# A change to a kernel

A Trainium2 kernel in raw Bass. Each change is traced through the code before it is run; then its result is given, and at the end why.

## The inputs

From the reference program:

~~~python
D_MODEL = 1024
BATCH = 1
SEQ = 256
DEPTH = 2
GRID_W = 64
CTX_LEN = 256
BLOCK = 128
EPS = 1e-6
ROPE_THETA = 10000.0
A_HEADS = 8
A_KV_HEADS = 2
A_HEAD_DIM = 128
A_Q = A_HEADS * A_HEAD_DIM
A_KV = A_KV_HEADS * A_HEAD_DIM
B_WIDTH = 512
B_CONV = 31
EVEN_IN = A_Q + 2 * A_KV + 2 * B_WIDTH
EVEN_OUT = A_Q + B_WIDTH
C_HEADS = 16
C_KV_HEADS = 2
C_HEAD_DIM = 64
C_WINDOW = 128
C_Q = C_HEADS * C_HEAD_DIM
C_KV = C_KV_HEADS * C_HEAD_DIM
D_INNER = 1024
D_HEAD_DIM = 64
D_HEADS = D_INNER // D_HEAD_DIM
D_STATE = 128
D_GROUPS = 2
D_CONV = 5
D_CHUNK = 128
D_XBC = D_INNER + 2 * D_GROUPS * D_STATE
ODD_CTX_LO = C_Q
ODD_CTX_HI = C_Q + 2 * C_KV + D_XBC + 2 * D_HEADS
ODD_IN = ODD_CTX_HI + D_INNER
ODD_OUT = C_Q + D_INNER
FFN_HIDDEN = -(-8 * D_MODEL // (3 * 256)) * 256
kernel_name = 'hybrid_prefix_diffusion_trunk'
~~~

The reference program's inputs, by name, type and shape:

~~~text
x: float32 [1, 256, 1024]
c: float32 [1, 1024]
ctx: float32 [1, 256, 1024]
c_ctx: float32 [1024]
mod_w: float32 [2, 1024, 6144]
mod_b: float32 [2, 6144]
norm1_g: float32 [2, 1024]
norm2_g: float32 [2, 1024]
ffn_w_in: float32 [2, 1024, 5632]
ffn_w_out: float32 [2, 2816, 1024]
ev_w_in: float32 [1, 1024, 2560]
ev_w_out: float32 [1, 1536, 1024]
ev_q_g: float32 [1, 128]
ev_k_g: float32 [1, 128]
ev_dw_w: float32 [1, 31, 512]
ev_dw_b: float32 [1, 512]
ev_cn_g: float32 [1, 512]
ev_cn_b: float32 [1, 512]
od_w_in: float32 [1, 1024, 3872]
od_w_out: float32 [1, 2048, 1024]
od_q_g: float32 [1, 64]
od_k_g: float32 [1, 64]
od_sink: float32 [1, 16]
od_conv_w: float32 [1, 5, 1536]
od_conv_b: float32 [1, 1536]
od_dt_bias: float32 [1, 2, 16]
od_A_log: float32 [1, 2, 16]
od_D: float32 [1, 16]
od_gnorm_g: float32 [1, 1024]
~~~

## The kernel

This version passes the check below. Parts that the changes do not touch are left out, as marked.

~~~python
import math
from contextlib import ExitStack
import numpy as np
import concourse.bass as bass
from concourse import mybir
F32 = mybir.dt.float32
F32R = mybir.dt.float32r
BF16 = mybir.dt.bfloat16
ALU = mybir.AluOpType
ACT = mybir.ActivationFunctionType
AX = mybir.AxisListType
P = 128
D = 1024
KD = D // P
# ... lines 15 to 17 left out
TT = T // P
LT = LAT // P
# ... lines 20 to 26 left out
C_HEADS, C_HD, C_WINDOW = 16, 64, 128
S_HEADS, S_HD, S_STATE, S_GROUPS, S_CONV = 16, 64, 128, 2, 5
S_INNER = S_HEADS * S_HD
# ... lines 30 to 92 left out
DWB, CNG, CNB, CVB, GNG, CVEC, AQG, AKG, CQG, CKG, CVW = 128, 132, 136, 140, 152, 160, 176, 177, 178, 179, 180
# ... lines 94 to 109 left out
def build_trunk(nc, a, out):
    with ExitStack() as ctx:
# ... lines 112 to 124 left out
        def view(name, shape, offset, dtype=F32):
            return nc.alloc_sbuf_tensor_at(name, [P] + list(shape), dtype, offset=offset)
        r_x, r_h, r_big = region(KD * T * 4), region(2 * KD * T * 4), region(2 * 12 * T * 4)
# ... lines 128 to 132 left out
        hid_hi = view("hid_hi", [12, T], r_big, F32R)
        hid_lo = view("hid_lo", [12, T], r_big + 12 * T * 4, F32R)
        mixC_hi = view("mixC_hi", [16, LAT], r_big, F32R)
        mixC_lo = view("mixC_lo", [16, LAT], r_big + 16 * LAT * 4, F32R)
# ... lines 137 to 147 left out
        qsc = view("qsc", [TT, 16], region(256))
        r_sm = region(192)
        sm, smC = view("sm", [3, 8], r_sm), view("smC", [3, 8, 2], r_sm)
# ... lines 151 to 153 left out
        ysum, epsc = small[:, 0:4], small[:, 4:5]
        DTB, ALOG, DSK, SINK = rows[:, 0:32], rows[:, 32:64], rows[:, 64:80], rows[:, 80:96]
        assert VEC_N == DWW + B_CONV * BT
        xin = view("xin", [TT, D], r_h)
        vrow = view("vrow", [3, P], r_big)
# ... lines 159 to 169 left out
        sgate = view("sgate", [BT, T], r_big)
        sqA = view("sqA", [2, 2, T], r_big + 8192)
        ptap = view("ptap", [T], r_big + 20480)
        ropeT = view("ropeT", [2, LAT], r_big + 32768 - 2048)
        V = view("V", [TT, A_KV * A_HD], r_big + 8 * T * 4)
        Y = view("Y", [BT, T], r_big + 20 * T * 4)
# ... lines 176 to 182 left out
        qrow = view("qrow", [P], r_big)
        krt = view("krt", [2 * P], r_big + 24576)
# ... lines 185 to 187 left out
        Vc = view("Vc", [TT, 2 * C_HD], r_misc + 14336)
# ... lines 189 to 192 left out
        dts = view("dts", [8, TT * 32], r_misc + 24576)
        dt_, da = dts[:, 6, :], dts[:, 7, :]
        XB = view("XB", [XBC_T, 2, LAT + S_CONV - 1], r_big)
        r_xc = r_big + 24960
        XC = view("XC", [10, T], r_xc)
        Cc = view("Cc", [S_GROUPS, LAT], r_xc + 10 * T * 4)
# ... lines 199 to 205 stand in the diff
        yN = view("yN", [KD, LAT], r_h + 20480)
        yrs = view("yrs", [LAT], r_h + 28672)
        yroot = view("yroot", [2, P], r_h + 29696)
        EX = view("EX", [14, 16], r_xc + 22528)
# ... lines 210 to 224 left out
        otile = view("otile", [LT, D], r_h)
# ... lines 226 to 228 left out
        acc = psum("acc", [P, 4, 512])
# ... lines 230 to 235 left out
        S = {}
        def s(name):
            if name not in S:
                S[name] = sem(name)
            return S[name]
# ... lines 241 to 253 left out
        C_Q = C_HEADS * C_HD
        C_X = C_Q + 4 * C_HD
# ... lines 256 to 261 left out
        for n, (_, src, col) in enumerate(blocksA):
# ... lines 263 to 271 left out
        for k, item in enumerate(ev_out_blocks[3:]):
# ... lines 273 to 275 left out
        def add_ffn(l):
            FF.append((len(stream), NW()))
            for half, nt in enumerate(HALF):
# ... lines 279 to 293 left out
        for n, (kind, src, col) in enumerate(blocksC):
# ... lines 295 to 306 left out
        from_w = view("from_w", [2, S_INNER], r_split + idle)
        SCALED = {(0, 0): from_w[:, 0, :], (1, 0): from_w[:, 1, :], (1, 1): XW[:, 0, :], (0, 1): XW[:, 1, :]}
        seg = view("seg", [4, 512], r_split + 16384 + idle)
        w_raw = [r for r, i in enumerate(stream) if i[0] == "w"]
        m_raw = [r for r, i in enumerate(stream) if i[0] == "mod"]
        w_index = {r: n for n, r in enumerate(w_raw)}
        m_index = {r: n for n, r in enumerate(m_raw)}
# ... lines 314 to 336 left out
        def _(sp):
            for t in range(0, TT, LT):
                src = (a["x"] if t < LT else a["ctx"])[0]
                sp.dma_start(xin[:, t:t + LT, :], src.rearrange("(t p) d -> p t d", p=P)).then_inc(s("x_loaded"), 16)
# ... lines 341 to 430 left out
            sp.wait_ge(s("out_stored"), 16 * 2 * LT)
# ... lines 432 to 462 left out
        RB = lambda q: (p5[:, :], p6, p7, pmod[:, :])[q % 4]
# ... lines 464 to 517 left out
        def _(act):
# ... lines 519 to 532 left out
            for f in range(1, KD, 2):
                act.wait_ge(s("xT_done"), f + 1)
                A(X[:, f, :], acc[:, f % 4, :], ACT.Copy).then_inc(s("xT_act"), 1)
# ... lines 536 to 545 left out
            def root(n, t):
                act.wait_ge(s("ss_mm"), KD * (n + 1))
                used = 32 * (t // P)
# ... lines 549 to 562 left out
            for f in range(KD):
                act.wait_ge(s("h_ready"), f + 1)
                A(Hhi[:, f, :], n_h0[:, f, :], ACT.Copy).then_inc(s("h_hi"), 1)
# ... lines 566 to 578 left out
            for n, (kind, _, _) in enumerate(blocksA):
# ... lines 580 to 597 left out
                if kind in ("k", "q"):
# ... lines 599 to 604 left out
                    A(QK[:, 2 * nk:2 * nk + 2, :], acc[:, lo:lo + 2, :], ACT.Copy,
                      scale=vec[:, g0:g0 + 1]).then_inc(read_act, 1)
                    nk += 1
                if nk == 2 and kind == "q":
                    act.wait_ge(s("aux_done"), 1)
                    A(krt[:, :], p5[:, 0:2 * P], ACT.Sqrt, scale=1.0 / A_HD, bias=epsc[:, 0:1]).then_inc(s("krt_ready"), 1)
            act.wait_ge(s("qrow_T"), 1)
            A(qsc[:, :, :], p5[:, 0:P].rearrange("p (t h) -> p t h", t=TT)[:, :, 0:16], ACT.Sqrt, scale=1.0 / A_HD,
              bias=epsc[:, 0:1]).then_inc(s("qsc_root"), 1)
            def attention(layer, units, O_hi, tile_units, pr, prT, nk_of, qcol, at_end, sink=None, between=None):
                n0 = layer * 32
                def out_hi(tile):
                    act.wait_ge(s("pv_done"), n0 + tile_units * (tile + 1))
                    w = tile_units * P if layer == 0 else LAT
                    A(O_hi[:, tile, 0:w], po[tile % 2][:, 0:w], ACT.Copy).then_inc(s("o_hi"), 1)
                def exp(u):
# ... lines 621 to 625 left out
                    A(pr[:, u % 3, c0 * P:T], sbank[u % 3][:, c0 * P:T], ACT.Exp, scale=qcol(u),
                      bias=sm[:, u % 3, 1:2], accum_out=sm[:, u % 3, 2:3]).then_inc(s("exp_done"), 1)
                    if sink is not None:
                        A(sm[:, u % 3, 3:4], sink(u), ACT.Exp, bias=sm[:, u % 3, 1:2]).then_inc(s("sink_done"), 1)
# ... lines 630 to 640 left out
            def copy_T(u, n, nk_of, prT):
# ... lines 642 to 645 left out
                A(prT[:, u % 2, 0:w], acc[:, 2 + u % 2, 0:w], ACT.Copy).then_inc(s("pT_copied"), 1)
# ... lines 647 to 656 left out
            def conv_activation():
                split(A_OUT + 1)
                for n, i in enumerate(CONV_ORDER):
# ... lines 660 to 663 left out
                    step(A(yz[:, i % 2, :], yc[:, i, :], ACT.Silu, scale=vec[:, CNG + i:CNG + i + 1],
                           bias=vec[:, CNB + i:CNB + i + 1]))
                    A(hid_hi[:, 8 + i, :], yz[:, i % 2, :], ACT.Copy).then_inc(s("mixA_hi"), 1)
# ... lines 667 to 680 left out
            def ffn(l, t):
                w = FF[l][1]
                for half, nt in enumerate(HALF):
# ... lines 684 to 688 left out
                    def up(w, q, it, pair, per, hcol):
                        split(w + q + 2, it)
                        act.wait_ge(read_dve, at(FFN_READS[l][2 * half]["dve"] + pair + 1, it, per))
                        A(hcol, f_h[:, :, 0:t], ACT.Copy).then_inc(s("hid_hi_done"), 1)
# ... lines 693 to 722 left out
            def xs_copy(k):
                act.wait_ge(s("xsT_done"), k + 1)
                A(xs_half(k), XS_BANK[k][:, :].rearrange("p (b n) -> p b n", b=2), ACT.Copy).then_inc(s("xs_act"), 1)
            for n, (kind, _, _) in enumerate(blocksC):
# ... lines 727 to 729 left out
                if n == 5:
                    act.wait_ge(s("dt_ready"), 1)
                    step(A(dts[:, 1, :], dts[:, 0, :], ACT.Abs))
                    step(A(dts[:, 1, :], dts[:, 1, :], ACT.Exp, scale=-1.0))
                    act.wait_ge(s("rows_loaded"), 64)
                    A(dts[:, 2, 0:32], ALOG, ACT.Exp).then_inc(s("spexp_ready"), 1)
# ... lines 736 to 746 left out
                if kind == "x":
# ... lines 748 to 750 left out
                    if j < 5:
                        for i in range(2):
                            ins = A(XB[:, 2 * j + i, :, 2:2 + LAT], acc[:, lo + i, :].rearrange("p (s t) -> p s t", s=2),
                                    ACT.Copy)
# ... lines 755 to 758 left out
                    else:
                        A(XB[:, 10:12, 0, 2:2 + LAT], acc[:, lo:lo + 2, 0:LAT], ACT.Copy).then_inc(read_act, 1)
                elif kind == "dt":
                    A(dtT[:, :], acc[:, lo, :], ACT.Copy).then_inc(read_act, 1)
                elif kind == "kv":
                    step(A(sqK, acc[:, lo, :].rearrange("p (s t) -> p s t", s=2), ACT.Square))
                    step(A(Kc[:, :], acc[:, lo, :], ACT.Copy, scale=vec[:, CKG:CKG + 1]))
                    A(vT[:, :], acc[:, lo + 1, :], ACT.Copy).then_inc(read_act, 1)
                elif kind == "q":
# ... lines 768 to 770 left out
                    A(Q[:, 2 * nq:2 * nq + 2, :], acc[:, lo:lo + 2, 0:LAT], ACT.Copy, scale=vec[:, CQG:CQG + 1])\
                        .then_inc(read_act, 1)
                    if nq == 0:
                        act.wait_ge(s("aux_done"), 6)
                        A(kroot, p5[:, :].rearrange("p (s t) -> p s t", s=2), ACT.Sqrt, scale=1.0 / C_HD, bias=epsc[:, 0:1])\
                            .then_inc(s("krt_ready"), 1)
                        act.wait_ge(s("vT_done"), 1)
                        A(Vc[:, :, :], pmod[:, :].rearrange("p (t n) -> p t n", t=TT), ACT.Copy).then_inc(s("v_ready"), 1)
                        act.wait_ge(s("da_ready"), 1)
                        step(A(dts[:, 1, 0:64], dts[:, 1, 0:64], ACT.Ln))
                        A(dts[:, 1, 0:64], dts[:, 1, 0:64], ACT.Copy, scale=-1.0).then_inc(s("lnd_ready"), 1)
                    if nq == 2:
# ... lines 783 to 785 left out
                        A(rowF[0:16, :], p5[0:16, :], ACT.Copy).then_inc(s("part_ready"), 1)
                        A(rowG[32:48, :], p5[32:48, :], ACT.Copy).then_inc(s("part_ready"), 1)
                        A(EX[:, :, :], pmod[:, 0:224].rearrange("p (n h) -> p n h", n=14), ACT.Exp)\
                            .then_inc(s("ex_ready"), 1)
                    if nq == 3:
                        act.wait_ge(s("rest_ready"), 2)
                        A(two(rowF[32:48, :]), restF, ACT.Copy).then_inc(s("part_ready"), 1)
                        A(two(rowG[0:16, :]), restG, ACT.Copy).then_inc(s("part_ready"), 1)
                    nq += 1
# ... lines 795 to 822 stand in the diff
            def gated_hi(p):
                if p == 0:
                    act.wait_ge(s("yrs_spread"), 1)
                    A(yrs[:, :], p5[:, 0:LAT], ACT.Copy).then_inc(s("yrs_ready"), 1)
                if 2 <= p <= 5:
                    for f in (2 * p - 4, 2 * p - 3):
                        act.wait_ge(s("yn_C"), f + 1)
                        A(mixC_hi[:, 8 + f, :], yN[:, f, :], ACT.Copy).then_inc(s("mixC_hi_done"), 1)
            def exp_pair(p):
# ... lines 832 to 835 left out
                for e in range(2):
                    h = 2 * tile + e
                    A(probC[:, p % 3, e, :], acc[:, 2 * ((p + 1) % 2) + e, :], ACT.Exp, scale=qsc[:, t, h:h + 1],
                      bias=smC[:, p % 3, 1, e:e + 1], accum_out=smC[:, p % 3, 2, e:e + 1]).then_inc(s("expC_done"), 1)
                act.wait_ge(s("skC_ready"), p + 1)
                A(smC[:, p % 3, 3, :], smC[:, p % 3, 7, :], ACT.Exp).then_inc(s("sinkC_done"), 1)
            def out_hi_C(tile):
                act.wait_ge(s("pvC_done"), 2 * tile + 2)
                A(mixC_hi[:, tile, :], p5[:, 0:LAT], ACT.Copy).then_inc(s("o_hi"), 1)
            exp_pair(0)
            for p in range(PAIRS):
# ... lines 847 to 851 left out
                A(probTC[:, p % 2, :, :], p67[:, :, :], ACT.Copy).then_inc(s("pTC_copied"), 1)
# ... lines 853 to 860 left out
            act.wait_ge(s("oT_done1"), 4 * LT)
            A(otile[:, 1, 512:1024], OUT_BANK[1][1][:, :], ACT.Copy).then_inc(s("out_ready1"), 1)
        @block.vector
        def _(dve):
# ... lines 865 to 867 left out
            V_.memset(epsc[:, :], EPS).then_inc(s("cvec_zero"), 1)
            V_.memset(cvec[:, :, :], 0.0).then_inc(s("cvec_zero"), 1)
            for f in range(0, KD, 2):
                if f == 4:
                    dve.wait_ge(s("vec_T"), 1)
                    V_.tensor_copy(vec[:, :], p7[:, 0:VEC_N]).then_inc(s("vec_ready"), 1)
                    step(V_.tensor_tensor(both_parts[0:4, :], cst("ident", 0, 2, 0, 4), cst("ident", 2, 4, 0, 4), ALU.add))
# ... lines 875 to 877 left out
            def mod_first(f0):
                b0 = MODB + f0
                for v in range(2):
                    src = pmod[:, 0:256].rearrange("p (b g c) -> p g b c", b=2, g=4)[:, :, :, v]
                    step(V_.tensor_tensor(mod[:, 0, f0:f0 + KD, v].rearrange("p (g b) -> p g b", g=4), src,
                                          vec[:, b0:b0 + KD].rearrange("p (g b) -> p g b", g=4), ALU.add))
            def first_scale():
# ... lines 885 to 888 left out
                for v in range(2):
                    step(V_.scalar_tensor_tensor(out=gain[:, 0, :, v], in0=mod[:, 0, SC1:SC1 + KD, v], scalar=1.0,
                                                 in1=vec[:, N1G:N1G + KD], op0=ALU.add, op1=ALU.mult))
# ... lines 892 to 909 left out
            def shifted_low():
                for f in range(KD):
                    dve.wait_ge(s("h2_hi"), f + 1)
                    for v in range(2):
                        cols = slice(v * LAT, (v + 1) * LAT)
                        ins = V_.scalar_tensor_tensor(out=Hlo[:, f, cols], in0=n_h0[:, f, cols],
                                                      scalar=mod[:, 0, SH1 + f, v:v + 1], in1=Hhi[:, f, cols].bitcast(F32),
                                                      op0=ALU.add, op1=ALU.subtract)
# ... lines 918 to 922 left out
            def mod_half(n):
                dve.wait_ge(s("modT_done"), n + 1)
                f0, b0 = (SC2, G2)[n - 5], MODB + 48 + (SC2, G2)[n - 5]
                for v in range(2):
                    src = pmod[:, 0:256].rearrange("p (b g c) -> p g b c", b=2, g=4)[:, :, :, v]
                    step(V_.tensor_tensor(mod[:, 1, f0:f0 + KD, v].rearrange("p (g b) -> p g b", g=4), src,
                                          vec[:, b0:b0 + KD].rearrange("p (g b) -> p g b", g=4), ALU.add))
                if n == 5:
                    for v in range(2):
                        step(V_.scalar_tensor_tensor(out=gain[:, 3, :, v], in0=mod[:, 1, SC2:SC2 + KD, v], scalar=1.0,
                                                     in1=vec[:, N2G + KD:N2G + 2 * KD], op0=ALU.add, op1=ALU.mult))
# ... lines 934 to 952 left out
            def inverse_root(n, t):
                used = 32 * (t // P)
                dve.wait_ge(s("rt_ready"), n + 1)
                V_.reciprocal(n_rs[0:used, :], n_rt[0:used, :]).then_inc(s("rs_ready"), 1)
# ... lines 957 to 982 left out
            V_.reciprocal(n_rs[:, :], n_rt[:, :]).then_inc(s("rs_ready"), 1)
# ... lines 984 to 1007 left out
            def rope(out2, rot, tmp, cos, sin):
                step(V_.tensor_tensor(tmp, rot, sin, ALU.mult))
                step(V_.tensor_tensor(out2, out2, cos, ALU.mult))
                V_.tensor_tensor(out2, out2, tmp, ALU.add).then_inc(s("rope_done"), 1)
# ... lines 1012 to 1056 left out
            for n in range(len(blocksA)):
# ... lines 1058 to 1073 left out
                if n == 7:
                    dve.wait_ge(s("krt_ready"), 1)
                    V_.reciprocal(krt[:, :], krt[:, :]).then_inc(s("kinv_ready"), 1)
# ... lines 1077 to 1085 left out
            dve.wait_ge(s("qsc_root"), 1)
            step(V_.reciprocal(qsc[:, :, :], qsc[:, :, :]))
            V_.tensor_scalar(qsc[:, :, :], qsc[:, :, :], A_HD ** -0.5, None, ALU.mult).then_inc(s("qsc_ready"), 1)
            dve.wait_ge(s("qsc_ready"), 1)
            def attention(layer, O_hi, O_lo, pr, nk_of, qcol, at_end, sink=None, between=None):
                n0 = 32 * layer
                def softmax_step(v, u):
# ... lines 1093 to 1117 left out
                    if u is not None:
                        step.need(inverse)
                        p_ = pr[:, u % 3, nk_of(u)[0] * P:T]
                        V_.tensor_scalar(p_, p_, sm[:, u % 3, 4:5], None, ALU.mult).then_inc(s("p_norm"), 1)
# ... lines 1122 to 1146 left out
            def conv_centre(u):
# ... lines 1148 to 1150 left out
                for i in {CONV_STATS + 3: (0, 1), CONV_STATS + 4: (2, 3)}.get(u, ()):
                    dve.wait_ge(s("mu_mm"), 1)
                    V_.scalar_tensor_tensor(out=yc[:, i, :], in0=pmod[:, :], scalar=-1.0 / B_WIDTH, in1=Y[:, i, :],
                                            op0=ALU.mult, op1=ALU.add).then_inc(s("yc_ready"), 1)
                if u == 31:
                    dve.wait_ge(s("lrt_ready"), 1)
                    V_.reciprocal(l_rt[:, 1, :], l_rt[:, 0, :]).then_inc(s("lrs_ready"), 1)
# ... lines 1158 to 1198 left out
            V_.tensor_tensor(stack[:, :], stack[:, :], cst("ident", 96, 128), ALU.add).then_inc(s("stack_ready"), 1)
# ... lines 1200 to 1203 left out
            def ffn(l, t):
                w = FF[l][1]
                hid = sum(HALF) // 2 * l
                for half, nt in enumerate(HALF):
# ... lines 1208 to 1240 left out
                    else:
                        for q in range(8):
# ... lines 1243 to 1250 left out
                            if l == 1 and q == 6:
                                dve.wait_ge(s("oT_done0"), 4 * LT)
# ... lines 1253 to 1257 left out
            def softplus():
# ... lines 1259 to 1271 left out
                by_tile = lambda x: x.rearrange("p (t h) -> p t h", t=TT)
                V_.scalar_tensor_tensor(out=by_tile(da), in0=by_tile(dt_), scalar=-1.0,
                                        in1=dts[:, 2, 0:32].unsqueeze(1).to_broadcast([P, TT, 32]), op0=ALU.mult,
                                        op1=ALU.mult).then_inc(s("da_ready"), 1)
            dt_of = lambda t, d: dts[:, 6, 32 * t + 16 * d:32 * t + 16 * d + 16]
            by_head = lambda x: x.rearrange("p b (h n) -> p b h n", n=S_HD)
            head_cols = lambda x: x.rearrange("p (b h) -> p b h", b=4).unsqueeze(3).to_broadcast([P, 4, 4, S_HD])
# ... lines 1279 to 1282 left out
            def btok_copy(k):
                dve.wait_ge(s("bT_done"), k + 1)
                t = XS_TILES[2 * k]
                V_.tensor_copy(Btok[:, t:t + 2, :], (p6, p5)[k][:, :].rearrange("p (t n) -> p t n", t=2))\
                    .then_inc(s("btok_ready"), 1)
            def xw(n):
                t = SRC[n][0]
                if n < 2:
                    dve.wait_ge(s("xs_act"), n + 1)
                    dve.wait_ge(s("xs_dve"), n + 1)
                else:
                    dve.wait_ge(s("xs_act"), 4)
                    dve.wait_ge(s("xs_dve"), 4)
                    dve.wait_ge(s("xw_used"), n - 1)
                V_.tensor_tensor(XW[:, n % 2, :].rearrange("p (b h n) -> p b h n", b=4, h=4), by_head(XS[t]),
                                 head_cols(DW[:, n, :]), ALU.mult).then_inc(s("xw_ready"), 1)
            def conv_pair(j):
                dve.wait_ge(read_act, C_READS[x_block(j)][1])
                dve.wait_ge(s("pads_C"), 2)
                for tap in range(S_CONV):
                    for i in (2 * j, 2 * j + 1):
                        o, src = conv_C(i)
                        if tap == 0:
                            ins = V_.tensor_scalar(o, src(0), cvw(0, i), vec[:, CVB + i:CVB + i + 1], ALU.mult, ALU.add)
                        else:
                            ins = V_.scalar_tensor_tensor(out=o, in0=src(tap), scalar=cvw(tap, i), in1=o, op0=ALU.mult,
                                                          op1=ALU.add)
# ... lines 1310 to 1316 left out
            for n, (kind, _, _) in enumerate(blocksC):
                if n:
                    split(w + n + 1)
                if n == 13:
# ... lines 1321 to 1327 left out
                    for i, (t, d, k) in enumerate(SRC):
# ... lines 1329 to 1331 left out
                if n == 14:
                    dve.wait_ge(s("qrow_T"), 2)
                    V_.tensor_copy(qsc[:, 0:LT, :], p6[:, 0:32].rearrange("p (t h) -> p t h", t=LT))\
                        .then_inc(s("qsc_copied"), 1)
                    xs_copy(2)
                    xs_copy(4)
                    xw(0)
                if n == 15:
                    xs_copy(6)
                    btok_copy(0)
                    xw(1)
                if n == 2:
                    mod_final(4)
                if n == 4:
                    dve.wait_ge(s("dtT_done"), 1)
                    dve.wait_ge(s("rows_loaded"), 64)
                    V_.tensor_tensor(dts[:, 0, :].rearrange("p (t h) -> p t h", t=TT),
                                     p7[:, 0:TT * 32].rearrange("p (t h) -> p t h", t=TT),
                                     DTB.unsqueeze(1).to_broadcast([P, TT, 32]), ALU.add).then_inc(s("dt_ready"), 1)
                if n == 7:
                    softplus()
                if n == 8:
# ... lines 1354 to 1357 left out
                    step(V_.reciprocal(kroot, kroot))
# ... lines 1359 to 1377 left out
                    dve.wait_ge(s("aux_done"), 7 + nq)
                    rope(Q[:, 2 * nq:2 * nq + 2, :], p6[:, :].rearrange("p (s t) -> p s t", s=2), ropeC, both(cst("cosC")),
                         both(cst("sinC")))
            dve.wait_ge(s("bT_done"), 2)
# ... lines 1382 to 1392 stand in the diff
                ins.then_inc(s("state_dve"), 1)
            def scaled(n):
                c, d = CHUNKS[n]
                dve.wait_ge(s("across_mm"), n + 1)
                V_.tensor_tensor(SCALED[c, d].rearrange("p (h n) -> p h n", n=S_HD),
                                 acc[:, 2 * (n % 2):2 * (n % 2) + 2, :].rearrange("p a (h n) -> p (a h) n", n=S_HD),
                                 EX[:, 10 + 2 * d + c, :].unsqueeze(2).to_broadcast([P, S_HEADS, S_HD]), ALU.mult)\
                    .then_inc(s("scaled_ready"), 1)
            def masked(k):
                b, c = SEG[k]
                dve.wait_ge(s("decay_ready"), 2 * k + 2)
                there, back = seg[:, 2 * k % 4, :], seg[:, (2 * k + 1) % 4, :]
                step(V_.tensor_tensor(there, there, back, ALU.add))
# ... lines 1406 to 1429 stand in the diff
                    f = 2 * b + i
                    y = XC[:, f, 0:LAT]
# ... lines 1432 to 1443 stand in the diff
                        dve.wait_ge(s("yrs_ready"), 1)
                    for f in (2 * p - 2, 2 * p - 1):
                        V_.scalar_tensor_tensor(out=yN[:, f, :], in0=XC[:, f, 0:LAT],
                                                scalar=vec[:, GNG + f:GNG + f + 1], in1=yrs[:, :], op0=ALU.mult,
# ... lines 1448 to 1453 left out
            def softmax_pairs(v, u):
# ... lines 1455 to 1459 left out
                if u is not None:
# ... lines 1461 to 1463 left out
                    summed = step.mark(V_.tensor_tensor(su[:, 6, :], su[:, 2, :], su[:, 3, :], ALU.add))
                if v is not None:
                    step.need(top)
                    top = step.mark(V_.tensor_tensor(sv[:, 5, :], sv[:, 0, :], qsc[:, t, heads2], ALU.mult))
                if u is not None:
                    step.need(summed)
                    inverse = step.mark(V_.reciprocal(su[:, 4, :], su[:, 6, :]))
                if v is not None:
# ... lines 1472 to 1475 left out
                    V_.scalar_tensor_tensor(out=sv[:, 7, :], in0=sv[:, 5, :], scalar=-1.0, in1=SINK[:, heads2],
                                            op0=ALU.mult, op1=ALU.add).then_inc(s("skC_ready"), 1)
# ... lines 1478 to 1486 left out
            dve.wait_ge(s("yrt_ready"), 1)
            V_.reciprocal(yroot[0:64, 1, :], yroot[0:64, 0, :]).then_inc(s("yrr_ready"), 1)
# ... lines 1489 to 1505 left out
            dve.wait_ge(s("oT_done1"), 4 * LT)
            V_.tensor_copy(otile[:, 0, 512:1024], OUT_BANK[1][0][:, :]).then_inc(s("out_ready0"), 1)
        @block.tensor
        def _(pe):
# ... lines 1510 to 1515 left out
            for f in range(KD):
# ... lines 1517 to 1523 left out
                for t in range(TT):
                    ins = T_(acc[:, f % 4, t * P:(t + 1) * P], xin[:, t, f * P:(f + 1) * P])
                ins.then_inc(s("xT_done"), 1)
            def mod_unit(m):
                n, k = m // KD, m % KD
                r = m_raw[m]
                pe.wait_ge(raw_loaded[r % RAW_SLOTS], 16 * (r // RAW_SLOTS + 1))
                if m == 0:
                    pe.wait_ge(s("cvec_ready"), 1)
                if k == 0 and n:
                    pe.wait_ge(s("mod_ready"), n)
                if k == 0 and n == 1:
                    pe.wait_ge(s("shift_ready"), 1)
                if n == 0:
                    if k == 4:
                        pe.wait_ge(s("mod_ready"), 1)
                    for kk in range(2 * (k % 4), 2 * (k % 4) + 2):
                        for g in range(4):
                            c0 = D * (kk % 2) + 256 * g
                            ins = mm(pmod[32 * g:32 * g + 32, 0:256], cvec[:, kk, :], raw[:, r % RAW_SLOTS, c0:c0 + 256],
                                     start=(kk == 0), stop=(kk == KD - 1))
                    ins.then_inc(mod_used, 1)
                    return
# ... lines 1547 to 1553 stand in the diff
                    for kk in range(2 * (k % 4), 2 * (k % 4) + 2):
                        for g in range(4):
                            c0 = D * (kk % 2) + 256 * g
                            ins = mm(pmod[32 * g:32 * g + 32, 0:256], cvec[:, kk, :], raw[:, r % RAW_SLOTS, c0:c0 + 256],
                                     start=(kk == 0), stop=(kk == KD - 1))
                else:
                    for g in range(4):
                        ins = mm(pmod[32 * g:32 * g + 32, :], cvec[:, k, :], raw[:, r % RAW_SLOTS, g * 512:(g + 1) * 512],
                                 start=(k == 0), stop=(k == KD - 1))
                ins.then_inc(mod_used, 1)
# ... lines 1564 to 1585 left out
            for f in range(KD):
                sum_square(0, f, T)
                if f in (1, 3, 5):
                    mod_unit(f // 2)
            mod_unit(3)
# ... lines 1591 to 1612 left out
            def first_ready(j):
                pe.wait_ge(s("h_lo"), j + 1)
                if j == 4:
                    for m in range(4, 7):
                        mod_unit(m)
# ... lines 1618 to 1629 left out
            def second_product(outs, hi, lo, rhs, upper):
                for m, o in enumerate(outs):
# ... lines 1632 to 1649 left out
            def paired_product(blocks, rhs, ready, enter):
                for j0 in (0, KD // 2):
                    for b, (outs, hi, lo, width) in enumerate(blocks):
                        enter(b, j0)
                        for j in range(j0, j0 + KD // 2):
                            ready(j)
                            xh, xl = rhs(j)
                            for m, o in enumerate(outs):
# ... lines 1658 to 1844 left out
            def out_block(l, n):
                w, kt, hi, lo, t, reads0, waits, norm = OUT[l]
                pair, part = OUT_ORDER[l][n]
                for sem_, count in waits.get(n, ()):
# ... lines 1849 to 1973 left out
            for n, (kind, _, _) in enumerate(blocksC):
# ... lines 1975 to 1984 left out
                elif kind == "dt":
                    part_ready(w + n, 1)
                    for k0 in range(0, KD, TT):
                        for part, xt in enumerate((Hhi, Hlo)):
                            for g in range(TT):
# ... lines 1990 to 2000 left out
                if n == 3:
                    pe.wait_ge(read_act, C_READS[2][1])
                    pe.wait_ge(s("stack_ready"), 1)
                    for t in range(TT):
# ... lines 2005 to 2010 left out
                if n == 8:
                    pe.wait_ge(s("mod_ready"), 5)
                    for t in range(TT):
                        ins = T_(pmod[:, t * P:(t + 1) * P], vT[:, t * P:(t + 1) * P])
                    ins.then_inc(s("vT_done"), 1)
                if n == 9:
# ... lines 2017 to 2020 left out
                    for n_, (c, d) in enumerate(ROWS):
# ... lines 2022 to 2026 left out
                    by_tile = dts[:, 7, :].rearrange("p (t d h) -> p t d h", t=TT, d=2)
                    for i, (tri, k, t0, t1, d, start, stop) in enumerate(CUM):
# ... lines 2029 to 2036 left out
                if n == 13:
                    pe.wait_ge(s("qrow_ready"), 2)
                    pe.wait_ge(s("rope_done"), 10)
                    for t in range(LT):
# ... lines 2041 to 2047 left out
                if n == 14:
# ... lines 2049 to 2054 left out
                    pe.wait_ge(s("qsc_copied"), 1)
# ... lines 2056 to 2067 left out
            def across(n):
                c, d = CHUNKS[n]
                for g in range(2):
                    ins = mm(acc[:, 2 * (n % 2) + g, :], Cc[:, g, c * P:(c + 1) * P], state[:, SEG_STATE[c, d], g, :],
                             start=True, stop=True)
                ins.then_inc(s("across_mm"), 1)
            def decays(q):
                (b, c), d = SEG[q // 2], q % 2
                if q >= 4:
                    pe.wait_ge(s("decay_ready"), q - 3)
                n = 2 * c + d
                mm(heads4(RB(q)), identB[:, :], maskB[:, 1 - d, :].unsqueeze(1).to_broadcast([P, 4, P]), start=True, stop=False)
                mm(heads4(RB(q)), rowG[0:80, n * P:(n + 1) * P], sel[0:80, 1, 4 * b:4 * b + 4].unsqueeze(2).to_broadcast([80, 4, P]),
                   start=False, stop=False)
                for h in range(4):
                    ins = mm(RB(q)[:, h * P:(h + 1) * P], sel[0:80, 0, 4 * b + h:4 * b + h + 1].to_broadcast([80, P]),
                             rowF[0:80, n * P:(n + 1) * P], start=False, stop=h == 3)
                ins.then_inc(s("seg_mm"), 1)
            def states(first, last):
                for n, (t, k, start, stop) in enumerate(((2, 0, 1, 0), (3, 0, 0, 1), (0, 1, 1, 1), (2, 2, 1, 0), (3, 2, 0, 1),
                                                         (1, 3, 1, 1))):
                    if not first <= n < last:
                        continue
                    pe.wait_ge(s("xw_ready"), n + 1)
                    for g in range(2):
# ... lines 2093 to 2107 stand in the diff
            states(5, 6)
            pe.wait_ge(s("state_act"), 4)
            across(0)
            pe.wait_ge(s("state_dve"), 2)
            across(1)
            pe.wait_ge(s("scaled_ready"), 1)
# ... lines 2114 to 2119 stand in the diff
                    pe.wait_ge(s("ysq_ready"), f + 1)
                    for g in range(LT):
# ... lines 2122 to 2139 stand in the diff
                        ins = mm(acc[:, b, i * LAT + c_ * P:i * LAT + (c_ + 1) * P],
# ... lines 2141 to 2148 stand in the diff
            def scores_pair(p):
                tile, t = p // 2, p % 2
                if p >= 2:
                    pe.wait_ge(s("expC_done"), 2 * p - 2)
# ... lines 2153 to 2161 left out
            def turn_pair(p):
# ... lines 2163 to 2165 left out
                for e in range(2):
                    for j in range(TT):
                        ins = T_(p67[:, e, j * P:(j + 1) * P], probC[:, p % 3, e, j * P:(j + 1) * P])
                ins.then_inc(s("pTC_done"), 1)
            def pv_pair(p):
# ... lines 2171 to 2174 left out
                for j in range(TT):
                    for e in range(2):
                        ins = mm(p5[64 * e:64 * e + 64, t * P:(t + 1) * P],
                                 Vc[:, j, tile // 4 * C_HD:(tile // 4 + 1) * C_HD], probTC[:, p % 2, e, j * P:(j + 1) * P],
                                 start=(j == 0), stop=(j == TT - 1))
                ins.then_inc(s("pvC_done"), 1)
# ... lines 2181 to 2193 stand in the diff
                        ins = mm(p5[:, g * P:(g + 1) * P], cst("spread", g * P, (g + 1) * P, 0, 64), yroot[0:64, 1, :],
                                 start=True, stop=True)
                    ins.then_inc(s("yrs_spread"), 1)
                turn_pair(p)
# ... lines 2198 to 2209 left out
SEG = [(b, c) for b in range(4) for c in range(2)]
# ... lines 2211 to 2224 left out
CONV_ORDER = (2, 3, 0, 1)
MOD_STEPS = {u: u for u in range(8)}
MOD_TURN = 8
MOD_EARLY = 3
# ... lines 2229 to 2235 stand in the diff
          "od_q_g", "od_k_g", "od_sink", "od_conv_w", "od_conv_b", "od_dt_bias", "od_A_log", "od_D", "od_gnorm_g"]
def kernel(**inputs):
    import concourse.bacc as bacc
    from concourse.bass_utils import run_bass_kernel_spmd
# ... lines 2240 to 2249 left out
~~~

## The check

Each version is built for the chip and then run in the instruction-level simulator with its race detector on. The run must end, and the outputs must be finite and agree with the reference within bounds. A version can fail by a data race, a semaphore race, a deadlock, NaN or inf, wrong values, a read of memory that it has not written, or a refusal by the build. The simulator fills memory that was never written with NaN and refuses most reads of bytes that still belong to an earlier tile.

## Change 1, to the kernel above

~~~diff
--- before.py
+++ after.py
@@ -199,7 +199,7 @@
         HF = view("HF", [2, KD, T], r_h)
         XS = [HF[:, t // 2, 4 * (t % 2):4 * (t % 2) + 4, LAT:T] for t in range(TT)]
         state = view("state", [4, 2, 512], r_big)
-        Btok = view("Btok", [TT, S_GROUPS * S_STATE], r_big + 12288)
+        Btok = view("Btok", [TT, S_GROUPS * S_STATE], r_big + 28672)
         XW = view("XW", [2, S_INNER], r_big + 16384)
         Dcol = view("Dcol", [KD], region(32))
         ysq = view("ysq", [2, LAT], r_misc + 24576 + 512)
@@ -795,28 +795,37 @@
                 elif kind == "z":
                     f = 2 * (n - 12)
                     A(Z[:, f:f + 2, :], acc[:, lo:lo + 2, 0:LAT], ACT.Silu).then_inc(read_act, 1)
-            act.wait_ge(s("qsc_copied"), 1)
-            A(qsc[:, 0:LT, :], qsc[:, 0:LT, :], ACT.Sqrt, scale=1.0 / C_HD, bias=epsc[:, 0:1]).then_inc(s("qsc_root"), 1)
+            step(A(sm[:, 0, 7:8], epsc[:, 0:1], ACT.Exp))
             act.wait_ge(s("cb_mm"), 1)
             A(CB, pmod[:, :].rearrange("p (n i) -> p n i", n=4), ACT.Copy).then_inc(s("cb_ready"), 1)
-            for k in range(4):
-                act.wait_ge(s("xw_used"), (2, 2, 5, 5)[k])
-                A(state[:, k // 2 * 2, k % 2, :], acc[:, k % 2, :], ACT.Copy)\
-                    .then_inc(s("state_act"), 1)
+            def decay(q):
+                act.wait_ge(s("seg_mm"), q + 1)
+                if q >= 4:
+                    act.wait_ge(s("intra_mm"), q // 2 - 1)
+                A(seg[:, q % 4, :], RB(q), ACT.Exp).then_inc(s("decay_ready"), 1)
+            def state_copy(k):
+                act.wait_ge(s("xw_used"), 3 * k + 2)
+                for g in range(2):
+                    A(state[:, 2 * k, g, :], acc[:, g, :], ACT.Copy).then_inc(s("state_act"), 1)
+            decay(0)
+            decay(1)
+            state_copy(0)
+            state_copy(1)
+            decay(2)
+            decay(3)
             def square_y(b):
                 for f in (2 * b, 2 * b + 1):
                     act.wait_ge(s("yg_ready"), f + 1)
                     if f >= 2:
                         act.wait_ge(s("ssy_mm"), f - 1)
                     A(ysq[:, f % 2, :], XC[:, f, 0:LAT], ACT.Square).then_inc(s("ysq_ready"), 1)
-            for q in range(16):
-                act.wait_ge(s("seg_mm"), q + 1)
-                if q >= 4:
-                    act.wait_ge(s("intra_mm"), q // 2 - 1)
-                A(seg[:, q % 4, :], RB(q), ACT.Exp).then_inc(s("decay_ready"), 1)
-                if q % 4 == 3 and q > 3:
-                    square_y(q // 4 - 1)
-            A(sm[:, 0, 7:8], epsc[:, 0:1], ACT.Sqrt)
+            for q in range(4, 16):
+                decay(q)
+                if q in (9, 13):
+                    square_y(q // 4 - 2)
+            act.wait_ge(s("qsc_copied"), 1)
+            A(qsc[:, 0:LT, :], qsc[:, 0:LT, :], ACT.Sqrt, scale=1.0 / C_HD, bias=epsc[:, 0:1]).then_inc(s("qsc_root"), 1)
+            square_y(2)
             square_y(3)
             act.wait_ge(s("ssy_mm"), KD)
             A(yroot[0:64, 0, :], pssy[0:64, :], ACT.Sqrt, scale=1.0 / S_INNER, bias=epsc[0:64, 0:1]).then_inc(s("yrt_ready"), 1)
@@ -1382,11 +1391,11 @@
             btok_copy(1)
             def join(k, used):
                 dve.wait_ge(s("state_act"), 2 * k)
-                dve.wait_ge(s("xw_used"), used)
                 to, frm = state[:, 2 * k - 1, :, :], state[:, 2 * k - 2, :, :]
                 step(V_.tensor_tensor(to.rearrange("p g (h n) -> p (g h) n", n=S_HD),
                                       frm.rearrange("p g (h n) -> p (g h) n", n=S_HD),
                                       EX[:, 7 + k, :].unsqueeze(2).to_broadcast([P, S_HEADS, S_HD]), ALU.mult))
+                dve.wait_ge(s("xw_used"), used)
                 for g in range(2):
                     ins = V_.tensor_tensor(state[:, 2 * k - 1, g, :], state[:, 2 * k - 1, g, :],
                                            acc[:, 2 + g, :], ALU.add)
@@ -1406,24 +1415,23 @@
                 V_.tensor_tensor(heads4(there), heads4(there),
                                  CB[:, 2 * c + b // 2, :].unsqueeze(1).to_broadcast([P, 4, P]), ALU.mult)\
                     .then_inc(s("m_ready"), 1)
+            def both_ways(c, used):
+                dve.wait_ge(s("scaled_ready"), used)
+                V_.tensor_tensor(SCALED[c, 0], SCALED[c, 0], SCALED[c, 1], ALU.add).then_inc(s("across_ready"), 1)
             xw(2)
+            masked(0)
             xw(3)
+            xw(4)
             join(1, 3)
-            xw(4)
             xw(5)
-            masked(0)
             join(2, 6)
             scaled(0)
             scaled(1)
             masked(1)
             scaled(2)
+            both_ways(1, 3)
             scaled(3)
-            dve.wait_ge(s("scaled_ready"), 4)
-            for c in range(LT):
-                V_.tensor_tensor(SCALED[c, 0], SCALED[c, 0], SCALED[c, 1], ALU.add).then_inc(s("across_ready"), 1)
-            dve.wait_ge(s("qsc_root"), 2)
-            step(V_.reciprocal(qsc[:, 0:LT, :], qsc[:, 0:LT, :]))
-            step(V_.tensor_scalar(qsc[:, 0:LT, :], qsc[:, 0:LT, :], C_HD ** -0.5, None, ALU.mult))
+            both_ways(0, 4)
             def gate_y(b):
                 dve.wait_ge(s("inter_mm"), b + 1)
                 for i in range(2):
@@ -1432,12 +1440,15 @@
                     step(V_.scalar_tensor_tensor(out=y, in0=y, scalar=Dcol[:, f:f + 1],
                                                  in1=acc[:, b, i * LAT:(i + 1) * LAT], op0=ALU.mult, op1=ALU.add))
                     V_.tensor_tensor(y, y, Z[:, f, :], ALU.mult).then_inc(s("yg_ready"), 1)
-            for k in range(8):
-                if k >= 2:
-                    masked(k)
-                if k % 2 == 0 and k:
-                    gate_y(k // 2 - 1)
-            gate_y(3)
+            for b in range(4):
+                if b < 3:
+                    masked(2 * b + 2)
+                    masked(2 * b + 3)
+                if b == 3:
+                    dve.wait_ge(s("qsc_root"), 2)
+                    step(V_.reciprocal(qsc[:, 0:LT, :], qsc[:, 0:LT, :]))
+                    step(V_.tensor_scalar(qsc[:, 0:LT, :], qsc[:, 0:LT, :], C_HD ** -0.5, None, ALU.mult))
+                gate_y(b)
             def gated_norm(p):
                 if 1 <= p < 5:
                     if p == 1:
@@ -1547,7 +1558,7 @@
                 if k == 0 and n == 3:
                     pe.wait_ge(s("yn_ready"), BT)
                 if k == 0 and n == 5:
-                    pe.wait_ge(s("yrt_ready"), 1)
+                    pe.wait_ge(s("decay_ready"), 16)
                 if k == 4 and n == 5:
                     pe.wait_ge(s("mod_ready"), 6)
                 if n == 5:
@@ -2093,15 +2104,15 @@
                         ins = mm(acc[:, 2 * (k % 2) + g, :], Btok[:, t, g * P:(g + 1) * P],
                                  XW[:, n % 2, g * 512:(g + 1) * 512], start=bool(start), stop=bool(stop))
                     ins.then_inc(s("xw_used"), 1)
-            states(0, 3)
             pe.wait_ge(s("rows_ready"), 2)
             pe.wait_ge(s("maskB_ready"), 4)
-            pe.wait_ge(s("cb_ready"), 1)
             pe.wait_ge(s("xs_act"), 4)
             decays(0)
             decays(1)
+            states(0, 3)
             pe.wait_ge(s("state_act"), 2)
             states(3, 5)
+            pe.wait_ge(s("cb_ready"), 1)
             decays(2)
             decays(3)
             pe.wait_ge(s("state_dve"), 1)
@@ -2114,6 +2125,8 @@
             across(2)
             pe.wait_ge(s("scaled_ready"), 2)
             across(3)
+            decays(4)
+            decays(5)
             pe.wait_ge(s("scaled_ready"), 3)
             def sum_y(b):
                 for f in (2 * b, 2 * b + 1):
@@ -2122,18 +2135,15 @@
                         ins = mm(pssy[32 * g:32 * g + 32, :], cst("ones", 0, 32), ysq[:, f % 2, g * P:(g + 1) * P],
                                  start=(f == 0), stop=(f == KD - 1))
                     ins.then_inc(s("ssy_mm"), 1)
-            for k, (b, c) in enumerate(SEG):
+            def intra(k):
+                b, c = SEG[k]
                 pe.wait_ge(s("m_ready"), k + 1)
                 for h in range(4):
                     ins = mm(acc[64 * (h % 2):64 * (h % 2) + 64, b, h // 2 * LAT + c * P:h // 2 * LAT + (c + 1) * P],
                              XS[c][:, b, h * S_HD:(h + 1) * S_HD], seg[:, 2 * k % 4, h * P:(h + 1) * P],
                              start=(c == 0 and h < 2), stop=False, skip_group_check=True)
                 ins.then_inc(s("intra_mm"), 1)
-                for q in (2 * k + 4, 2 * k + 5):
-                    if q < 16:
-                        decays(q)
-                if c == 0:
-                    continue
+            def inter(b):
                 pe.wait_ge(s("across_ready"), 2)
                 for c_ in range(LT):
                     for i in range(2):
@@ -2141,8 +2151,20 @@
                                  SCALED[c_, 0][:, (2 * b + i) * P:(2 * b + i + 1) * P], cst("ident"), start=False,
                                  stop=(c_ == 1), skip_group_check=True)
                 ins.then_inc(s("inter_mm"), 1)
-                if k % 2 == 1 and k > 1:
-                    sum_y(k // 2 - 1)
+            for b in range(4):
+                intra(2 * b)
+                intra(2 * b + 1)
+                if b < 3:
+                    decays(4 * b + 6)
+                    decays(4 * b + 7)
+                inter(b)
+                if b < 2:
+                    decays(4 * b + 8)
+                    decays(4 * b + 9)
+                if b:
+                    sum_y(b - 1)
+            for k in (0, 1):
+                mod_unit(KD * 5 + k)
             sum_y(3)
             pe.wait_ge(s("k2_ready"), 1)
             pe.wait_ge(s("yg_ready"), KD)
@@ -2181,13 +2203,11 @@
             scores_pair(0)
             pe.wait_ge(s("yrt_ready"), 1)
             scores_pair(1)
-            for k in (0, 1):
+            for k in (2, 3):
                 mod_unit(KD * 5 + k)
             for p in range(PAIRS):
                 if p + 2 < PAIRS:
                     scores_pair(p + 2)
-                for k in MOD_STEPS_C.get(p, ()):
-                    mod_unit(KD * 5 + k)
                 if p == 0:
                     pe.wait_ge(s("yrr_ready"), 1)
                     for g in range(LT):
@@ -2229,7 +2249,6 @@
 MOD_WAIT = ((3, 4, 5), (6, 7))
 MOD_LAST = ((0, 1, 2), (3,))
 PAIRS = C_HEADS * LT // 2
-MOD_STEPS_C = {p: (p + 2,) for p in range(2)}
 MOD_TURN_C = 6
 INPUTS = ["x", "c", "ctx", "c_ctx", "mod_w", "mod_b", "norm1_g", "norm2_g", "ffn_w_in", "ffn_w_out", "ev_w_in",
           "ev_w_out", "ev_q_g", "ev_k_g", "ev_dw_w", "ev_dw_b", "ev_cn_g", "ev_cn_b", "od_w_in", "od_w_out",
~~~

### Trace

1. The hunks in order.
 - `Btok` moves from `r_big + 12288` to `r_big + 28672`.
 - ACT: new helpers `decay` and `state_copy`, `square_y` calls at q = 9 and 13, the qsc root after decay 15, and an Exp in place of a Sqrt on `sm[:, 0, 7:8]`.
 - DVE `join`: the `xw_used` wait moves below the multiply into `state`.
 - DVE order: `masked(0)` comes earlier, and `both_ways` splits the across sum.
 - DVE gate loop: two `masked` calls per block, and the qsc reciprocal at b = 3.
 - PE `mod_unit`: unit 5 waits `decay_ready` 16 instead of `yrt_ready`.
 - PE: `decays(0)` and `decays(1)` precede `states(0, 3)`; `cb_ready` is waited before `decays(2)`.
 - PE: `decays(4)` and `decays(5)` come early, `intra` and `inter` are split, and mod units 40 to 43 move. `MOD_STEPS_C` goes.

2. The ACT and PE order at the start. PE issues decays 0 and 1, then `states(0, 3)`, which needs `xw_ready` 3. DVE runs `xw(2)` before `masked(0)`, but does `xw(2)` need something later? It waits `xw_used` 1, from states n = 0, whose `xw_ready` 1 came from block 14. Then `masked(0)` needs `decay_ready` 2, `xw(3)` needs `xw_used` 2 and `xw(4)` needs 3. PE reaches states n = 3, 4 after `state_act` 2, given by `state_copy(0)` at `xw_used` 2. No cycle here. `masked(0)` also reads CB, whose copy precedes both decays on ACT, with `decay_ready` 2 after it.

3. The accumulators. n = 0, 1 (k = 0) use acc banks 0 and 1; n = 2 (k = 1) uses banks 2 and 3; n = 3, 4 (k = 2) use 0 and 1 after `state_act` 2; n = 5 uses 2 and 3 after `state_dve` 1. `state_copy(1)` waits `xw_used` 5. `join` reads banks 2 and 3 after `xw_used` 3 or 6. All closed by those waits.

4. Can the early multiply in `join(2, 6)` damage a source of a running matmul? `state` is 4*2*512*4 = 16384 bytes, and `state[:, 3]` covers 12288 to 16384 from `r_big`. That was the old `Btok`, still read by states n = 5. The new place removes that overlap, so the later wait is harmless to this region.

5. The middle loop. ACT decay 4 needs `intra_mm` 1, and PE runs decays 4 and 5 and then `intra(0)` on `m_ready` 1. `masked(2)` needs decay 6 in count, and `masked(3)` needs 8; PE issues decays 6 and 7 after `intra(1)`, before `inter(0)`. `masked(4)` needs 10: decays 8 and 9 follow `inter(0)`. `square_y(0)` after decay 9 needs `yg_ready` 2 from `gate_y(0)`, which needs only `inter_mm` 1. `square_y(1)` after decay 13 needs `ssy_mm` 1, 2 from `sum_y(0)`, which follows decays 12 and 13. Decays 14 and 15 are issued at b = 2. Last trip: `square_y(2)` needs `ssy_mm` 3 and 4 from `sum_y(1)`, before b = 3. DVE at b = 3 waits `qsc_root` 2, which ACT gives after decay 15 without needing `gate_y(3)`. No deadlock.

6. Banks of acc for `intra`. `intra(0)` starts bank 0 after `scaled_ready` 3, so across(2) has been read. Banks 2 and 3 wait for across(3): `inter(0)` waits `across_ready` 2, and `both_ways(0, 4)` is that second increment, after `scaled_ready` 4. Bank 2 is first written by `intra(4)`, after that. Closed.

7. pmod. RB(15) is pmod, and unit 40 waits `decay_ready` 16, so every Exp read is done. CB is read before `decays(3)` through `cb_ready` 1. Closed.

8. p5 and p6. RB(0) is p5, which `btok_copy(1)` on DVE reads; `decays(0)` now precedes the `xw_ready` 3 wait that came after that copy on DVE. Does another wait order it? `rows_ready` 2 and `xs_act` 4 are in front, and a `btok_ready` wait must stand in omitted lines, since `xw(0)` precedes `btok_copy(0)`. Its count is left out. This stays a possible race, not a shown one.

9. Who owns the bytes at the new `Btok`? It is 4*256*4 = 4096 bytes, 28672 to 32768 from `r_big`. `XW` ends at 16384 + 8192 = 24576. `r_xc = r_big + 24960`, and `XC` is [10, 512] fp32, 2048 bytes a tile, so it covers 24960 to 45440. Relative to `r_xc`, Btok is 3712 to 7808: `XC[:, 1, 416:512]`, all of `XC[:, 2, :]`, and `XC[:, 3, 0:416]`.

10. Is that part of `XC` dead by then? Btok is written by `btok_copy(0)` at n = 15 and `btok_copy(1)` after the loop. Afterwards `gate_y(1)` takes f = 2, 3 with `y = XC[:, f, 0:LAT]` and computes `in0=y, scalar=Dcol[:, f:f + 1], in1=acc[...]`, mult then add. So the skip term D*x needs the conv output in `XC[:, 2, 0:256]` (29056 to 30080) and `XC[:, 3, 0:256]` (31104 to 32128). Both ranges lie wholly inside Btok. No printed line restores them; `XS` is a transposed copy elsewhere and is not this operand.

11. Effect: 256 of 1024 gated channels over all latent tokens get D times transposed B values. These are finite. They enter y, the gated norm's sum of squares (so every channel's scale) and `mixC_hi`. No NaN arises, as the bytes are written, and the two accesses are on one engine with many waits between. `gate_y(1)` overwrites Btok only after `inter_mm` 2, long after the states matmuls, so that direction is ordered.

12. Would the race detector catch the overlap first? PE transposes of `XC` into the `XS` banks also read these bytes, and `btok_copy(0)` waits `bT_done` 1. Whether every XS transpose precedes that increment is in omitted lines. If all do, no race exists.

13. Weighing: the overlap of `Btok` with live `XC` tiles 2 and 3 is certain on every schedule and, unless the simulator refuses the read, gives finite wrong outputs. The p5 order and the XS transposes are possible races resting on unseen lines. The forecast is wrong values.

Verdict before the run: it gives wrong values (chance of passing: 4 in 100).

### Result

The version failed with a data race.

~~~text
PsumBankConflict: PSUM bank conflict (core 0): PE WRITE(acc) and the earlier DVE READ(acc) both use PSUM bank 0, partitions 0-31, and nothing orders them: the earlier instruction is DVE instruction #818 and engine PE is only synchronized with DVE instructions through #817.
Prior Instruction I-3845 : DVE TensorScalarPtr out=[dt.float32@XC_111_set+512:[[5120, 128], [1, 256]]] in=[dt.float32@XC_111_set+512:[[5120, 128], [1, 256]], dt.float32@Dcol_117_set+1:[[8, 128], [1, 1]], dt.float32@acc_set+256:[[2048, 128], [1, 256]]] op0=AluOpType.mult reverse0=False op1=AluOpType.add reverse1=False apply_transpose=False is_tensor_scalar_addr=False is_scalar_tensor_tensor=True is_tensor_tensor_scan=False negate_second_output=False  update:S[dve_step]++1
Current Instruction I-8855 :  PE Matmult wait:S[ysq_ready]>=1 out=[dt.float32@acc_set:[[2048, 32], [1, 128]]] in=[dt.float32@ysq_118_set:[[512, 128], [1, 128]], dt.float32@const_60_set+128:[[3008, 128], [1, 32]]] start_tensor_calc=True stop_tensor_calc=False tile_size=(128, 32) tile_position=(0, 0) 
~~~

## Trying a fix

PE's write is `sum_y(0)`, f = 0: it starts `pssy` in acc bank 0 behind `ysq_ready` 1. DVE #818 is the second block of `gate_y(0)` (XC offset 512, `Dcol` 1, acc offset 256). `ysq_ready` 1 proves only `yg_ready` 1, hence #817. Formerly `intra(3)` waited for `m_ready` 4, and `masked(3)` followed `gate_y(0)`. The new DVE loop puts both `masked` calls first, so that cover is gone. PE needs `yg_ready` 2; only `sum_y(0)` shares a bank with its gate. Steps 9 to 11 name a second fault still hidden: `Btok` lies on live `XC`. At 12288 it meets `state[:, 3]`, which `join(2, 6)` multiplies into while `states(5, 6)` may read it. So `Btok` returns and `join(2, 6)` alone waits first.

~~~diff
--- before.py
+++ after.py
@@ -200,5 +200,5 @@
         XS = [HF[:, t // 2, 4 * (t % 2):4 * (t % 2) + 4, LAT:T] for t in range(TT)]
         state = view("state", [4, 2, 512], r_big)
-        Btok = view("Btok", [TT, S_GROUPS * S_STATE], r_big + 28672)
+        Btok = view("Btok", [TT, S_GROUPS * S_STATE], r_big + 12288)
         XW = view("XW", [2, S_INNER], r_big + 16384)
         Dcol = view("Dcol", [KD], region(32))
@@ -1393,4 +1393,6 @@
                 dve.wait_ge(s("state_act"), 2 * k)
                 to, frm = state[:, 2 * k - 1, :, :], state[:, 2 * k - 2, :, :]
+                if k == 2:
+                    dve.wait_ge(s("xw_used"), used)
                 step(V_.tensor_tensor(to.rearrange("p g (h n) -> p (g h) n", n=S_HD),
                                       frm.rearrange("p g (h n) -> p (g h) n", n=S_HD),
@@ -2130,4 +2132,6 @@
             pe.wait_ge(s("scaled_ready"), 3)
             def sum_y(b):
+                if b == 0:
+                    pe.wait_ge(s("yg_ready"), 2)
                 for f in (2 * b, 2 * b + 1):
                     pe.wait_ge(s("ysq_ready"), f + 1)
~~~

`yg_ready` 2 follows both reads of acc bank 0, and `gate_y(0)` needs only `inter_mm` 1, already issued, so no cycle arises. `xw_used` 6 needs `xw_ready` 6 and `state_dve` 1, both earlier on DVE. `Btok` regains its proven bytes, and `join(1, 3)` keeps its early multiply into `state[:, 1]`. The remaining risk is a later race around the moved mod units or the qsc root, whose omitted neighbours cannot be checked; a pass is likely. Chance of passing: 84 in 100.

The patched version passed the check.

The run confirms that the race is gone, on the simulator and not on a chip. The new wait cures it; `ysq_ready` 2 at f = 0 would also serve. No run tested the `Btok` and `join` hunks alone, so the second fault rests on the code. They take back the move of `Btok` and, for `join(2, 6)`, the overlap of its multiply with the last states matmuls; its second `xw_used` wait is redundant.

## Why change 1 failed

The rule is in the message and in the Trainium skill's PSUM page: two engines on one bank and quadrant collide even at disjoint columns. A chip can raise PSUM_COLLISION and return wrong read data if the two overlap in time; not run. Before the change the DVE order `gate_y(0)`, `masked(3)` made PE's `m_ready` wait cover both reads. For `Btok`, the rule is that a view may take only bytes whose last reader has finished.

The trace in hindsight. Step 5 followed `square_y(0)` and `sum_y(0)` only for deadlock, and step 6 checked acc for `intra` alone. No step asked where `pssy` lives or whether `gate_y(0)` had finished reading when `sum_y(0)` writes. Its declaration is left out, but acc fills four banks and `p5`, `p6`, `p7`, `pmod` fill the other four, all cycled by `RB` up to decay 15. That pointed to acc for `pssy`. Banks 2 and 3 still wait for `intra(4)` and later, and bank 1 is read by `gate_y(1)`, which `sum_y(0)` does not wait for. Bank 0, whose block `sum_y(0)` sums, was the one to suspect.

Steps 9 to 11 recount correctly, and what they found is a second fault by the code, though no run shows it; the patched version puts `Btok` back at 12288 and does not have it. Step 13 erred in ranking it first: the checker stops at the earlier unordered pair. The patched version keeps the order behind step 8's `p5` question, and no conflict is reported there.

To carry over. When consumers are reordered on one engine, list what each semaphore count used to prove about the calls ahead of it. Then check every matmul that reuses a PSUM bank against the other engines' reads and writes of that bank in the same 32-partition quadrants, whichever columns they take.
